# A change to a kernel

A Trainium2 kernel in Tile. Each change is traced through the code before it is run; then its result is given, and at the end why.

## The inputs

From the reference program:

~~~python
D_MODEL = 1024
BATCH = 1
SEQ = 256
DEPTH = 1
GLA_HEADS = 4
GLA_DK = 32
GLA_DV = 64
GLA_GATE_RANK = 16
GLA_TAU = 16.0
GLA_CHUNK = 64
DIFF_HEADS = 4
DIFF_D = 64
DIFF_QBLOCK = 128
RET_HEADS = 4
RET_DK = 64
RET_DV = 64
RET_CHUNK = 128
T5_BUCKETS = 32
T5_MAX_DIST = 128
N_EXPERTS = 32
TOP_K = 4
D_FF = D_MODEL
SWIGLU_LIMIT = 7.0
SWIGLU_ALPHA = 1.702
MOE_BLOCK = 256
PLE_DIM = 256
DEEPNORM_ALPHA = (2 * DEPTH) ** 0.25
DEEPNORM_BETA = (8 * DEPTH) ** -0.25
LN_EPS = 1e-5
HEAD_NORM_EPS = 1e-5
MIX_WIDTH = GLA_HEADS * GLA_DV + DIFF_HEADS * 2 * DIFF_D + RET_HEADS * RET_DV
IN_SPLITS = (GLA_HEADS * GLA_DK, GLA_HEADS * GLA_DK, GLA_HEADS * GLA_DV, GLA_GATE_RANK, GLA_HEADS * GLA_DV,
             DIFF_HEADS * 2 * DIFF_D, DIFF_HEADS * 2 * DIFF_D, DIFF_HEADS * 2 * DIFF_D,
             RET_HEADS * RET_DK, RET_HEADS * RET_DK, RET_HEADS * RET_DV, RET_HEADS * RET_DV)
IN_WIDTH = sum(IN_SPLITS)
kernel_name = "hymba_gla_diff_retnet_moe_deepnorm"
def setup_inputs(seed: int = 0) -> dict:
    key = jax.random.key(seed)
    ks = jax.random.split(key, 24)
    f32 = jnp.float32
    def nrm(k, shape, scale):
        return jax.random.normal(k, shape, f32) * scale
    return {
        "x": nrm(ks[0], (BATCH, SEQ, D_MODEL), 1.0),
        "p": nrm(ks[1], (DEPTH, BATCH, SEQ, PLE_DIM), 1.0),
        "w_in": nrm(ks[2], (DEPTH, D_MODEL, IN_WIDTH), D_MODEL ** -0.5),
        "w_gla_gate": nrm(ks[3], (DEPTH, GLA_GATE_RANK, GLA_HEADS * GLA_DK), GLA_GATE_RANK ** -0.5),
        "b_gla_gate": nrm(ks[4], (DEPTH, GLA_HEADS * GLA_DK), 0.1),
        "gla_norm_g": 1.0 + nrm(ks[5], (DEPTH, GLA_DV), 0.02),
        "diff_lambda": nrm(ks[6], (DEPTH, 4, DIFF_D), 0.1),
        "diff_norm_g": 1.0 + nrm(ks[7], (DEPTH, 2 * DIFF_D), 0.02),
        "w_out": nrm(ks[8], (DEPTH, MIX_WIDTH, D_MODEL), MIX_WIDTH ** -0.5 * DEEPNORM_BETA),
        "rel_bias": nrm(ks[9], (T5_BUCKETS, DIFF_HEADS), 0.5),
        "ln1_g": 1.0 + nrm(ks[10], (DEPTH, D_MODEL), 0.02),
        "ln1_b": nrm(ks[11], (DEPTH, D_MODEL), 0.02),
        "w_router": nrm(ks[12], (DEPTH, D_MODEL, N_EXPERTS), D_MODEL ** -0.5),
        "b_router": nrm(ks[13], (DEPTH, N_EXPERTS), 0.01),
        "w_gate_up": nrm(ks[14], (DEPTH, N_EXPERTS, D_MODEL, 2 * D_FF), D_MODEL ** -0.5),
        "b_gate_up": nrm(ks[15], (DEPTH, N_EXPERTS, 2 * D_FF), 0.01),
        "w_down": nrm(ks[16], (DEPTH, N_EXPERTS, D_FF, D_MODEL), D_FF ** -0.5 * DEEPNORM_BETA),
        "b_down": nrm(ks[17], (DEPTH, N_EXPERTS, D_MODEL), 0.01),
        "w_ple_gate": nrm(ks[18], (DEPTH, D_MODEL, D_MODEL), D_MODEL ** -0.5),
        "b_ple_gate": nrm(ks[19], (DEPTH, D_MODEL), 0.01),
        "w_ple_proj": nrm(ks[20], (DEPTH, PLE_DIM, D_MODEL), PLE_DIM ** -0.5 * DEEPNORM_BETA),
        "ln2_g": 1.0 + nrm(ks[21], (DEPTH, D_MODEL), 0.02),
        "ln2_b": nrm(ks[22], (DEPTH, D_MODEL), 0.02),
    }
def setup_inputs(seed=0):
    import zlib
    import numpy as np
    out = dict(_drawn_inputs(seed))
    spreads = {}
    factors = {'b_gla_gate': 3.85,
     'gla_norm_g': 6.635,
     'diff_norm_g': 3.616,
     'b_router': 3.117,
     'b_gate_up': 8.0,
     'b_down': 8.0,
     'b_ple_gate': 57.266,
     'ln2_g': 7.544,
     'ln2_b': 7.784}
    for name, (base, spread) in spreads.items():
        noise = np.random.default_rng([zlib.crc32(name.encode()), seed]).standard_normal(out[name].shape)
        drawn = base * np.exp(spread * noise) if base else spread * noise
        out[name] = __import__('jax').numpy.asarray(drawn.astype(out[name].dtype))
    for name, factor in factors.items():
        out[name] = (out[name] * factor).astype(out[name].dtype)
    return out
~~~

## The kernel

This version passes the check below. Parts that the changes do not touch are left out, as marked.

~~~python
import math
from contextlib import nullcontext, ExitStack
import numpy as np
import concourse.bass as bass
import concourse.tile as tile
from concourse import mybir
from concourse._compat import with_exitstack
F32 = mybir.dt.float32
F32R = mybir.dt.float32r
BF16 = mybir.dt.bfloat16
I32 = mybir.dt.int32
U32 = mybir.dt.uint32
# ... lines 13 to 17 left out
P = 128
D = 1024
S = 256
NT = S // P
NK = D // P
NE = 32
NSLOT = 64
NOVER = 32
ALPHA = 2.0 ** 0.25
LAM_INIT = 0.2
EPS = 1e-5
NEG = -1.0e30
LEVELS = (256, 128, 64, 32, 16, 8, 4, 2)
RING = 22
# ... lines 32 to 38 stand in the diff
NRUN = NE
C_DEC = 0
C_COS = C_DEC + 1024
C_SIN = C_COS + 256
C_HSEL = C_SIN + 256
C_BIG = C_HSEL + 6
C_ID = 0
C_IOTA = C_ID + 128
C_TRI = C_IOTA + 64
# ... lines 48 to 65 left out
def shape_constants():
    c = np.zeros((P, C_BIG), np.float32)
    lm = np.zeros((P, 7 * 64), np.int32)
    i = np.arange(P)
    lg = np.log1p(-np.exp2(-5.0 - np.arange(4, dtype=np.float64)))
    rel = (np.arange(256)[None, :] - i[:, None]).astype(np.float64)
    dec = np.where(rel[:, None, :] >= 0, np.exp(np.maximum(rel, 0)[:, None, :] * lg[None, :, None]), 0.0) / 8.0
    c[:, C_DEC:C_DEC + 1024] = dec.reshape(P, 1024)
    pos = np.arange(S, dtype=np.float32)
    lin = np.linspace(0.0, 1.0, 32, dtype=np.float32)
    angle = np.repeat(np.float32(1.0) / (np.float32(10000.0) ** lin), 2).astype(np.float32)
    ph = (pos[:, None] * angle).astype(np.float32)
    sgn = np.where(np.arange(64) % 2 == 0, -1.0, 1.0)
    c[:, C_COS:C_COS + 256] = np.tile(np.cos(ph), (1, 2)).T
    c[:, C_SIN:C_SIN + 256] = np.tile(np.sin(ph) * sgn, (1, 2)).T
    for n, b in enumerate(LEVELS[1:]):
        h = b // 2
        t = np.array([q * b + h + r for q in range(P // b) for r in range(h)])
# ... lines 84 to 86 left out
    c[:, C_HSEL:C_HSEL + 4] = (i[:, None] // 32) == np.arange(4)[None, :]
    c[:, C_HSEL + 4:C_HSEL + 6] = (i[:, None] // 32) % 2 == np.arange(2)[None, :]
    s = np.zeros((P, C_SMALL), np.float32)
    s[:, C_ID:C_ID + 128] = np.eye(P)
    s[:, C_IOTA:C_IOTA + 64] = np.arange(1, 65)[None, :]
    s[:, C_TRI:C_TRI + 128] = i[:, None] < i[None, :]
    n = np.arange(256)
    nf = np.maximum(n, 1).astype(np.float32)
    large = 16 + (np.log(nf / np.float32(16)) / np.float32(math.log(8.0)) * np.float32(16)).astype(np.int32)
    buck = np.where(n < 16, n, np.minimum(large, 31))
    s[:32, C_BUCK:C_BUCK + 256] = (np.arange(32)[:, None] == buck[None, :])
    return c, s, lm
def lay_out(inp):
    a = {n: np.asarray(inp[n]) for n in _INS}
    r = np.zeros((P, R_ALL), np.float32)
    r[:, R_LN1G:R_LN1G + 8] = a["ln1_g"][0].reshape(8, P).T
    r[:, R_LN1B:R_LN1B + 8] = a["ln1_b"][0].reshape(8, P).T
    r[:, R_PLEB:R_PLEB + 8] = a["b_ple_gate"][0].reshape(8, P).T
# ... lines 105 to 109 left out
    glr = r[:, R_GLR:R_GLR + 256].reshape(P, 8, 32)
    glr[:, :, :16] = a["w_in"][0, :, 512:528].reshape(8, P, 16).transpose(1, 0, 2)
    r[:, R_GLR:R_GLR + 256] = glr.reshape(P, 256)
    for g in range(4):
        r[32 * g:32 * g + 16, R_GG:R_GG + 128] = a["w_gla_gate"][0]
    r[:, R_WR:R_WR + 256] = a["w_router"][0].reshape(8, P, NE).transpose(1, 0, 2).reshape(P, 256)
    r[0, R_RBROW:R_RBROW + NE] = a["b_router"][0]
    big, small, lmask = shape_constants()
    bgu = a["b_gate_up"][0].reshape(NE, 4, 2, P, 2).transpose(3, 4, 2, 1, 0)
    by_rows = lambda m, n: m.reshape(-1, n, P, m.shape[-1]).transpose(0, 2, 1, 3).reshape(-1, P, n * m.shape[-1])
    cols = lambda m, c, n: by_rows(m[:, c:c + n], m.shape[0] // P)[0]
    halves = lambda m, c: np.concatenate([cols(m, c, P), cols(m, c + P, P)], axis=1)
    w_in, w_last, w_pg, w_pp = a["w_in"][0], a["w_down"][0, NE - 1], a["w_ple_gate"][0], a["w_ple_proj"][0]
    return {
        "x": by_rows(a["x"][0], NT)[0], "xT": by_rows(np.ascontiguousarray(a["x"][0].T), NK)[0],
        "pT": by_rows(np.ascontiguousarray(a["p"][0, 0].T), 2)[0],
        "w_in": np.stack([(cols if c in (O_GO, *NATURAL) else halves)(w_in, c, *([256] if c in (O_GO, *NATURAL) else []))
                          for c in ZORDER]),
# ... lines 128 to 134 stand in the diff
        "ln2": np.concatenate([a["ln2_g"], a["ln2_b"]], axis=1), "big": big, "small": small, "lmask": lmask,
    }
@with_exitstack
def kernel_body(ctx, tc, x, xT_in, pT_in, w_in, w_out, diff_lambda, params, bgu_in, w_gate_up,
                      w_down, w_last, b_down, w_ple_gate, w_ple_proj, ln2, big, small, lmask_in, out, debug=None):
    nc = tc.nc
    dbg = debug or {}
    cp = ctx.enter_context(tc.tile_pool(name="cp", bufs=1))
    ring = ctx.enter_context(tc.tile_pool(name="ring", bufs=1))
# ... lines 144 to 154 left out
    loaded = {}
    def want(key, fn, dtype=F32):
        pending.append((key, fn, dtype))
    def aside(fn):
        pending.append((None, fn, None))
    def pump():
        while pending and (free or pending[0][0] is None):
            key, fn, dtype = pending.pop(0)
            if key is None:
                fn()
# ... lines 165 to 167 left out
            loaded[key] = fn(t)
    def done(key):
        loaded.pop(key)
        free.append(where.pop(key))
        pump()
    def temp(key, dtype=F32, pick=-1):
        t, s = slot_tile(dtype, pick)
        where[key] = s
        loaded[key] = t
        return t
    def retake(old, key, dtype=F32):
        loaded.pop(old)
        free.append(where.pop(old))
        return temp(key, dtype)
    def carve(t, *shapes):
        res, o = [], 0
        for sh in shapes:
            n = int(np.prod(sh))
            v = t[:, o:o + n]
            if len(sh) == 2:
                v = v.rearrange("p (a b) -> p a b", a=sh[0])
            o += n
            res.append(v)
        return res
    def load_cols(c, parts):
        def fn(u):
# ... lines 194 to 197 left out
        return fn
    def load_blocks(src, k):
        def fn(u):
            nc.sync.dma_start(u, src)
            return u.rearrange("p (k c) -> p k c", k=k)
        return fn
    def load_halves(src):
        def fn(u):
            for sl in (slice(0, 1024), slice(1024, 2048)):
                nc.sync.dma_start(u[:, sl], src[:, sl])
            return u.rearrange("p (h c w) -> p c h w", h=2, c=8)
        return fn
    def load_flat(src):
        def fn(u):
            nc.sync.dma_start(u, src)
            return u
        return fn
    def load_bd(u):
        nc.sync.dma_start(u[:NE, :D], b_down[0])
        return u[:NE, :D]
# ... lines 218 to 225 left out
    xT = temp("xT").rearrange("p (k t) -> p k t", k=NK)
    def load_first_cols(u):
        xu = xT.rearrange("p k t -> p (k t)")
        for q in range(4):
            sl = slice(512 * q, 512 * q + 512)
# ... lines 231 to 239 left out
    for i in WORDER:
        want(("wo", i), load_blocks(w_out[i], 2))
    want("xs", load_x)
    aside(lambda: load_third())
    room = {3: "act", 5: "swi", 12: "acc", 24: "out"}
    n_want = RING
    for e in range(NRUN + 1):
        units = []
        if e < NRUN:
            units += [(("gu", e, k), load_flat(w_gate_up[0, e, k * P:(k + 1) * P, :])) for k in range(NK)]
        if e >= 1:
            for i in range(4):
# ... lines 252 to 258 stand in the diff
        if e == BIAS_AT:
            units.insert(0, ("bd", load_bd))
        if e == LN2_AT:
            units.append(("ln2", load_ln2))
        if e in PLE_AT:
            i = PLE_AT.index(e)
            if i == 0:
                units += [("x1T", lambda u: u), ("plt", lambda u: load_pT(u))]
            units.append((("ple", i), load_blocks(w_ple_gate[i], NK)))
        for key, fn in units:
# ... lines 269 to 272 left out
            want(key, fn)
# ... lines 274 to 277 left out
    bgu = cp.tile([P, 2, 8, NE], F32, name="bgu")
    epsc = cp.tile([P, 1], F32, name="epsc")
    onec = cp.tile([P, 1], F32, name="onec")
    ident = ci[:, C_ID:C_ID + 128]
    iota = ci[:, C_IOTA:C_IOTA + 64]
    nc.vector.memset(epsc, EPS)
    nc.vector.memset(onec, 1.0)
    xh = temp("xh", F32R).rearrange("p (k t) -> p k t", k=NK)
    xl = temp("xl", F32R).rearrange("p (k t) -> p k t", k=NK)
# ... lines 287 to 289 left out
    A0, A1, qs, kk = carve(t1u, (4, S), (4, P), (S,), (S,))
    qx, cumL, cumG, lx, nab = carve(t2u, (2, S), (S,), (S,), (S,), (S,))
    df2, ks2, qe2 = carve(t3u, (2, S), (2, S), (2, S))
    gvs, rvs, dvs = carve(t4u, (NT, 256), (NT, 256), (NT, 512))
    brev = t4u[:, 1024:2048].rearrange("p (h n) -> p h n", h=4)
    bias, *qp = carve(t5u, (4, 256), (S,), (S,))
    gog, rgg, *a0s = carve(t6u, (2, S), (2, S), (2, S), (2, S))
    dout = t4u[:, 0:1024].rearrange("p (h t) -> p h t", h=4)
    s2, kt2, on2 = [[q[:, i] for i in range(2)] for q in carve(t7u, (2, 2 * S), (2, S), (2, S))]
    s2 = [q.rearrange("p (m t) -> p m t", m=2) for q in s2]
    s3 = [q.rearrange("p (m t) -> p m t", m=2) for q in carve(t6u[:, 1024:2048], (2 * S,), (2 * S,))]
# ... lines 301 to 309 left out
    lfb, lpr, onesr = carve(t2u[:, 1536:2048], (4, 64), (2, 64), (P,))
    onesr = onesr[0:1]
    glr, sw = carve(t5u[:, 1536:2048], (S,), (S,))
# ... lines 313 to 321 left out
    def load_third():
        nc.sync.dma_start(bgu, bgu_in.rearrange("p (m n e) -> p m n e", m=2, n=8))
    pump()
    def keep_warm(n, warm, n_cols=512):
        pwm = ps.tile([P, 512], F32, name="pwm", tag="s", bufs=4)
        for _ in range(n):
            nc.tensor.matmul(pwm[:, :n_cols], warm, warm[:, None, :].to_broadcast([P, n_cols // P, P]), start=True, stop=True)
# ... lines 329 to 332 left out
    for h in range(4):
        sl = slice(2 * h, 2 * h + 2)
        nc.scalar.copy(xh[:, sl, :], xT[:, sl, :])
        nc.vector.tensor_tensor(xl[:, sl, :], xT[:, sl, :], xh[:, sl, :].bitcast(F32), op=ALU.subtract)
    def ps_z(name):
        return ps.tile([P, 512], F32, name=name, tag="z", bufs=4)
    def ps_s(name):
        return ps.tile([P, 512], F32, name=name, tag="s", bufs=4)
    nsplit = [0]
    def split(half):
# ... lines 343 to 346 left out
        nc.scalar.copy(wh, half)
        nc.vector.tensor_tensor(wl, half, wh.bitcast(F32), op=ALU.subtract)
        return wh, wl
    def z_transposed(c):
        u = loaded["z", c].rearrange("p (j k c) -> p j k c", j=2, k=NK)
        pz = ps_z("pzt").rearrange("p (j t) -> p j t", j=2)
        parts = [split(u[:, j]) for j in range(2)]
        done(("z", c))
        for j, (wh, wl) in enumerate(parts):
            for k in range(NK):
                nc.tensor.matmul(pz[:, j, :], wh[:, k, :], xh[:, k, :], start=k == 0, stop=False)
                nc.tensor.matmul(pz[:, j, :], wh[:, k, :], xl[:, k, :], start=False, stop=False)
            for k in range(NK):
                nc.tensor.matmul(pz[:, j, :], wl[:, k, :], xh[:, k, :], start=False, stop=k == NK - 1)
        return pz
    def z_natural(c, o):
        u = loaded["z", c].rearrange("p (k c) -> p k c", k=NK)
        pz = [ps_z("pzn")[:, :256] for _ in range(NT)]
        parts = [split(u[:, 4 * h:4 * h + 4, :]) for h in range(2)]
        done(("z", c))
        for h, (wh, wl) in enumerate(parts):
            for t in range(NT):
                sl = slice(t * P, (t + 1) * P)
# ... lines 370 to 374 left out
        for t in range(NT):
            nc.scalar.copy(o[:, t, :], pz[t])
    def z_unsplit(c):
        u = loaded["z", c].rearrange("p (k c) -> p k c", k=NK)
        pz = [ps_z("pzu")[:, :S] for _ in range(2)]
        for k in range(NK):
            for j in range(2):
                nc.tensor.matmul(pz[j], u[:, k, j * P:(j + 1) * P], xT[:, k, :], start=k == 0, stop=k == NK - 1)
# ... lines 383 to 394 left out
    pgl = ps_s("pgl")
    for k in range(NK):
# ... lines 397 to 401 left out
    pb = ps_s("pb")
# ... lines 403 to 407 left out
    nc.scalar.copy(bext[:, 127:383], pb[:4, :256])
# ... lines 409 to 416 left out
    pga = ps_s("pga")
# ... lines 418 to 423 left out
    nc.vector.scalar_tensor_tensor(lx, nab, -1.0 / 16.0, lx, op0=ALU.mult, op1=ALU.add)
# ... lines 425 to 427 left out
    nc.vector.tensor_tensor_scan(cumL, reset, lx, 0.0, op0=ALU.mult, op1=ALU.add)
    nc.vector.tensor_tensor_scan(cumG, onec.to_broadcast([P, S]), lx, 0.0, op0=ALU.mult, op1=ALU.add)
# ... lines 430 to 433 left out
    pd = ps_s("pd")
# ... lines 435 to 438 left out
    for t, a in ((0, A0), (1, A1)):
        for h in range(4):
            nc.vector.tensor_scalar(a[:, h, :P], ident, dgs[:, t * 4 + h:t * 4 + h + 1], None, op0=ALU.mult)
    def gla_level(n):
# ... lines 443 to 446 left out
        df, ks = df2[:, n % 2, :], ks2[:, n % 2, :]
        dv = df.rearrange("p (n b) -> p n b", b=b)
        nc.vector.tensor_tensor(dv, cv, cv[:, :, hb - 1:hb].to_broadcast([P, S // b, b]), op=ALU.subtract)
        nc.scalar.activation(dv[:, :, :hb], dv[:, :, :hb], AF.Exp, scale=-1.0)
        nc.scalar.activation(dv[:, :, hb:], dv[:, :, hb:], AF.Exp)
        nc.vector.tensor_tensor(ks, kk, df, op=ALU.mult)
        qe = qe2[:, n % 2, :].rearrange("p (h n b) -> p h n b", h=2, b=hb)
        nc.vector.tensor_tensor(qe, qx.rearrange("p h (n b) -> p h n b", b=b)[:, :, :, hb:],
                                dv[:, None, :, hb:].to_broadcast([P, 2, S // b, hb]), op=ALU.mult)
        qf = qe.rearrange("p h n b -> p h (n b)")
        pl = [ps_s("pl") for _ in range(2)]
        rows = [slice(0, 64), slice(64, 128)]
        if b == 256:
            for p, r in enumerate(rows):
                nc.tensor.matmul(pl[p][:, :S], ks[r, :P], qf[r], start=True, stop=True)
            for p in range(2):
                nc.scalar.copy(A0[:, 2 * p:2 * p + 2, P:], pl[p][:, :S].rearrange("p (h t) -> p h t", h=2))
            return
        for t in range(NT):
            for p, r in enumerate(rows):
                nc.tensor.matmul(pl[p][:, t * P:(t + 1) * P], ks[r, t * P:(t + 1) * P], qf[r, :, t * 64:(t + 1) * 64],
                                 start=True, stop=True)
        msk = lmask[:, (n - 1) * 64:n * 64].rearrange("p (n b) -> p n b", b=hb)
        for t, a in ((0, A0), (1, A1)):
            for p in range(2):
                nc.vector.copy_predicated(
                    a[:, 2 * p:2 * p + 2, :P].rearrange("p h (n b) -> p h n b", b=b)[:, :, :, hb:],
                    msk[:, None].to_broadcast([P, 2, P // b, hb]),
# ... lines 475 to 477 left out
    nc.vector.tensor_reduce(ls, lpr, axis=AX.X, op=ALU.add)
# ... lines 479 to 490 left out
    def split_mixed(i):
        v = (gog, dout[:, 0:2], dout[:, 2:4], rgg)[i]
        mh, ml = mix[i]
        ins = nc.scalar.copy(mh, v)
# ... lines 495 to 503 left out
    def diff_start(h, qz, kz):
        q, kt = qp[h % 2], a1s[:, h % 2]
        nc.scalar.activation(q, qz, AF.Copy, scale=0.125)
        nc.scalar.copy(kt, kz)
        pS = dS[h] = [ps_s("pS") for _ in range(2)]
        for t in range(NT):
            nk = (t + 1) * P
            for m in range(2):
                r = slice(m * 64, (m + 1) * 64)
                nc.tensor.matmul(pS[m][:, t * P:t * P + nk], q[r, t * P:(t + 1) * P], kt[r, :nk], start=True, stop=True)
    def diff_softmax(h, t):
        nk = (t + 1) * P
        s = turn3()
        for m in range(2):
            nc.vector.tensor_tensor(s[:, m, :nk], dS[h][m][:, t * P:t * P + nk], bias[:, h, S - nk:], op=ALU.add)
# ... lines 519 to 528 left out
        nc.vector.scalar_tensor_tensor(s[:, 0, :nk], s[:, 0, :nk], sm[:, 0:1], s[:, 1, :nk],
                                       op0=ALU.mult, op1=ALU.add)
# ... lines 531 to 554 left out
    def head_norm(o, po, blk, gcol):
# ... lines 556 to 558 left out
        nc.tensor.matmul(pm[:, :S], blk, sq, start=True, stop=True)
# ... lines 560 to 564 left out
    def diff_out(*heads):
        pos = {}
        for h in heads:
            a = aT[h].rearrange("p (a b) -> p a b", a=3)
            po = pos[h] = ps_s("po")
            nc.tensor.matmul(po[:, :S], dvs[:, 0, h * P:(h + 1) * P], a[:, 0:2, :], start=True, stop=False)
            nc.tensor.matmul(po[:, P:S], dvs[:, 1, h * P:(h + 1) * P], a[:, 2, :], start=False, stop=True)
        for h in heads:
            head_norm(dout[:, h, :], pos[h][:, :S], blk128, difg)
    def pair_out(v, a0, a1, pr, gcol, gate):
        po = ps_s("po")
# ... lines 576 to 582 left out
        nc.vector.tensor_tensor(gate[:, pr, :], gate[:, pr, :], o, op=ALU.mult)
# ... lines 584 to 590 left out
    for pr in range(2):
        rkt = turn(kt2)
        rotate(pk[:, pr, :], rkt)
        pa = [ps_s("pa") for _ in range(2)]
        for n0, n1, c in ((0, P, 0), (P, S, P)):
            for j in range(2):
                r = slice(j * 64, (j + 1) * 64)
# ... lines 598 to 610 left out
    wrt = par[:, R_WR:R_WR + 256].rearrange("p (k e) -> p k e", k=NK)
    prb = ps_s("prb")
    for k in range(NK):
        nc.tensor.matmul(prb[:1, :NE], par[:, R_LN1B + k:R_LN1B + k + 1], wrt[:, k, :], start=k == 0, stop=k == NK - 1)
    rbr = mp.tile([1, NE], F32, name="rbr")
    nc.vector.tensor_tensor(rbr, prb[:1, :NE], par[0:1, R_RBROW:R_RBROW + NE], op=ALU.add)
    nc.vector.tensor_tensor(wrt, wrt, par[:, R_LN1G:R_LN1G + NK, None].to_broadcast([P, NK, NE]), op=ALU.mult)
    nc.gpsimd.memset(onesr, 1.0)
    prs = ps_s("prs")
    for k in range(NK):
        nc.tensor.matmul(prs[:, :NE], blk128, wrt[:, k, :], start=k == 0, stop=k == NK - 1)
# ... lines 622 to 672 left out
    nc.vector.tensor_reduce(quarters, ident.rearrange("p (g e) -> p e g", g=4), axis=AX.X, op=ALU.add)
    pw = {}
    for t in range(NT):
        for nb in range(2):
            pw[t, nb] = ps_z("pw")
    def project(t, nb, i, kk_, first, last):
        wh, wl = parts[i][kk_]
        mh, ml = mix[i]
        sl = slice(nb * 512, (nb + 1) * 512)
        tk = slice(t * P, (t + 1) * P)
# ... lines 683 to 700 left out
    xnh = cp.tile([P, NT, D], F32R, name="xnh")
    xnl = cp.tile([P, NT, D], F32R, name="xnl")
    identr = cp.tile([P, P], F32R, name="identr")
    nc.scalar.copy(identr, ident)
    def residual(t, nb):
        sl = slice(nb * 512, (nb + 1) * 512)
        nc.vector.scalar_tensor_tensor(xs[:, t, sl], xs[:, t, sl], ALPHA, pw[t, nb], op0=ALU.mult, op1=ALU.add)
# ... lines 708 to 710 left out
    halves = (sr[:, 0:2], sr[:, 2:4], a1s, yT)
    def turn_half(t, nb):
        pt = ps_z("ptx").rearrange("p (k c) -> p k c", k=4)
        v = halves[2 * t + nb].rearrange("p a (b c) -> p (a b) c", b=2)
        for k in range(4):
            tr = nc.tensor.transpose(pt[:, k, :], xs[:, t, (4 * nb + k) * P:(4 * nb + k + 1) * P], ident)
        ev = nc.vector.tensor_copy(v, pt) if t and nb else nc.scalar.copy(v, pt)
        xnT[t, nb] = v
        return tr, ev
    def logits(t, nb):
        tk = slice(t * P, (t + 1) * P)
# ... lines 722 to 724 left out
        if nb:
            (nc.vector.tensor_copy if t else nc.scalar.copy)(lgT[:, tk], plt[t][:, :P])
    def choose(t):
# ... lines 728 to 730 left out
        nc.vector.scalar_tensor_tensor(lt, rsc[:, 0, :], mv[:, 0:1], plg[:, t * NE:(t + 1) * NE],
                                       op0=ALU.mult, op1=ALU.add)
        nc.vector.scalar_tensor_tensor(lt, lt, mv[:, 1:2], rsc[:, 1, :], op0=ALU.mult, op1=ALU.add)
# ... lines 734 to 739 left out
    def normalise(t, mv):
        nmr = mp.tile([P, 1], F32, name="nmr", tag="nmr", bufs=2)
        nc.vector.scalar_tensor_tensor(nmr, mv[:, 0:1], -1.0, mv[:, 1:2], op0=ALU.mult, op1=ALU.mult)
        for nb in range(2):
            sl = slice(nb * 512, (nb + 1) * 512)
            nc.scalar.activation(xs[:, t, sl], xs[:, t, sl], AF.Identity, scale=mv[:, 1:2], bias=nmr)
    parts = {}
    for n, i in enumerate(WORDER):
        u = loaded["wo", i]
# ... lines 749 to 766 left out
    xs = loaded["xs"]
    st = [mp.tile([P, 2, 6], F32, name=f"st1{t}") for t in range(NT)]
    prt = ps_s("prt")
    plt = [ps_s("plt") for _ in range(NT)]
    plg, ppos, pcn = prt[:, 0:2 * NE], prt[:, 2 * NE:4 * NE], prt[:, 4 * NE:5 * NE]
    for t in range(NT):
        for nb in range(2):
# ... lines 774 to 777 left out
        for nb in range(2):
# ... lines 779 to 797 left out
    nc.vector.scalar_tensor_tensor(posm.rearrange("p t e -> p (t e)"), ppos, 1.0, mb.rearrange("p t e -> p (t e)"),
                                   op0=ALU.add, op1=ALU.mult)
    nc.tensor.matmul(pcn, ones, mb[:, 0, :], start=True, stop=False)
    nc.tensor.matmul(pcn, ones, mb[:, 1, :], start=False, stop=True)
    keep_warm(NWARM, ident[:, 0:64].bitcast(BF16), 256)
    def gates():
# ... lines 804 to 812 left out
        nc.vector.tensor_reduce(sx, ex, axis=AX.X, op=ALU.add)
        nc.vector.reciprocal(sx, sx)
        nc.vector.tensor_tensor(G, ex, sx[:, :, None].to_broadcast([P, NT, NE]), op=ALU.mult)
# ... lines 816 to 818 left out
    ep = ctx.enter_context(tc.tile_pool(name="ep", bufs=1))
    rm = {}
    placed = [None]
    xe = ep.tile([P, NK, 4 * NSLOT], F32, name="xe")
    def bind(e):
        if e == 2:
            rm["yh"], rm["yl"] = carve(loaded["out"], (D,), (D,))
            return
        if e == 1:
            rm["yacc"] = loaded["acc"].rearrange("p (t d) -> p t d", t=NT)
            nc.gpsimd.memset(loaded["acc"], 0.0)
# ... lines 830 to 836 stand in the diff
    def affine_evac(o, pg, k, on_vector=0):
        gcol, bcol = par[:, R_LN1G + k:R_LN1G + k + 1], par[:, R_LN1B + k:R_LN1B + k + 1]
        if on_vector:
            nc.vector.tensor_scalar(o, pg, gcol, bcol, op0=ALU.mult, op1=ALU.add)
        else:
            nc.scalar.activation(o, pg, AF.Identity, scale=gcol, bias=bcol)
    def affine_transposed():
        x1T = loaded["x1T"].rearrange("p (k t) -> p k t", k=NK)
        for t in range(NT):
            for q in range(2):
                pt = ps_s("ptx")
                for k in range(4):
                    ch = slice((4 * q + k) * P, (4 * q + k + 1) * P)
# ... lines 850 to 858 left out
    def size_of(g):
        return min(4, NRUN - first_of(g)) if g else 2
    def onehots(g):
        n = size_of(g)
        Pm = ep.tile([P, NT, n, NSLOT], F32R, name="Pm", tag="Pm", bufs=1)
        sh = [P, NT, n, NSLOT]
        placed[0] = nc.vector.tensor_tensor(Pm, iota[:, None, None, :NSLOT].to_broadcast(sh),
                                            posm[:, :, first_of(g):first_of(g) + n, None].to_broadcast(sh),
                                            op=ALU.is_equal)
        return Pm
    def gather(g, Pm):
        n = size_of(g) * NSLOT
        w = 4 if g == 0 else 2
        for q in range(NK // w):
            pg = ps_s("pgx").rearrange("p (k s) -> p k s", k=w)
            for j in range(w):
                ch = slice((w * q + j) * P, (w * q + j + 1) * P)
# ... lines 876 to 884 left out
    def split_stream():
        for t in range(NT):
            nc.scalar.copy(xnh[:, t], xn[:, t])
            nc.vector.tensor_tensor(xnl[:, t], xn[:, t], xnh[:, t].bitcast(F32), op=ALU.subtract)
        done("xs")
    def gather_gates(g, Pm):
        o = 2 * g - first_of(group(2 * g))
        Cm = ep.tile([P, NT, 2, NSLOT], F32, name="Cm", tag="Cm", bufs=1)
        nc.vector.tensor_tensor(Cm, Pm[:, :, o:o + 2].bitcast(F32),
                                G[:, :, 2 * g:2 * g + 2, None].to_broadcast([P, NT, 2, NSLOT]), op=ALU.mult)
        pct = ps_s("pct")
        for t in range(NT):
            nc.tensor.transpose(pct[:, t * P:(t + 1) * P], Cm[:, t].rearrange("p e s -> p (e s)"), ident)
        if 2 * g + 2 == NRUN:
            CT = ep.tile([P, S], F32, name="CT")
            nc.vector.tensor_copy(CT, pct[:, :S])
            return CT
        PT = ep.tile([P, S], F32R, name="PT", tag="PT", bufs=2)
        gate = ep.tile([P, 1], F32, name="gate", tag="gate", bufs=2)
        nc.vector.tensor_scalar(PT, pct[:, :S], 0.0, None, op0=ALU.is_gt)
        nc.vector.tensor_reduce(gate, pct[:, :S], axis=AX.X, op=ALU.add)
        return PT, gate
    def swiglu(act, g, sg, pg, pu, bgu, e):
        sh = list(act.shape)
        bg, bu = (bgu[:, m, :, e:e + 1].to_broadcast(sh) for m in range(2))
        nc.vector.tensor_tensor(g, pg, bg, op=ALU.add)
        nc.vector.tensor_scalar(g, g, 7.0, None, op0=ALU.min)
        nc.scalar.activation(sg, g, AF.Sigmoid, scale=1.702)
        nc.vector.tensor_tensor(act, pu, bu, op=ALU.add)
# ... lines 914 to 927 stand in the diff
            sl = slice(nb * 512, (nb + 1) * 512)
            nc.scalar.activation(yh[:, sl], y[:, sl], AF.Copy, scale=gate)
            nc.vector.scalar_tensor_tensor(yl[:, sl], y[:, sl], gate, yh[:, sl].bitcast(F32),
                                           op0=ALU.mult, op1=ALU.subtract)
        return yh, yl
    def combine_pair(PT, ys):
        yacc = rm["yacc"]
        for t in range(NT):
            for nb in range(2):
                sl = slice(nb * 512, (nb + 1) * 512)
                pcb = ps_s("pcb")
                for i, v in enumerate(ys):
                    nc.tensor.matmul(pcb, PT[:, t * P:(t + 1) * P], v[:, sl], start=i == 0, stop=i == 1)
                nc.vector.tensor_tensor(yacc[:, t, sl], yacc[:, t, sl], pcb, op=ALU.add)
    def expert_up(e, pgu=None, ks=range(NK)):
        c0 = (e - first_of(group(e))) * NSLOT
        pgu = pgu or [ps_z("pgu") for _ in range(2)]
        for k in ks:
            w = loaded["gu", e, k]
            for b in range(2):
                for hf in range(2):
                    nc.tensor.matmul(pgu[b][hf * 64:(hf + 1) * 64, :], xe[:, k, c0:c0 + NSLOT],
                                     w[:, b * 1024 + hf * 512:b * 1024 + (hf + 1) * 512],
                                     start=k == 0, stop=k == NK - 1)
            done(("gu", e, k))
        return pgu
    def expert_evac(pgu):
        gs = rm["gs"]
        nc.scalar.copy(gs[:, 0, :], pgu[0])
        nc.vector.tensor_copy(gs[:, 1, :], pgu[1])
    def expert_act(e):
        gs = rm["gs"]
        pT = [ps_s("ptg"), ps_s("ptu")]
        for m in range(2):
            for j in range(2):
                for b in range(2):
                    n = (j * 2 + b) * 128
                    nc.tensor.transpose(pT[m][:, n:n + 128], gs[:, b, j * 256 + m:j * 256 + m + 255:2], ident)
        act = rm["act"][e % 2]
        v = [q.rearrange("p (n s) -> p n s", n=8) for q in pT]
        swiglu(act, rm["g"], rm["sg"], v[0], v[1], bgu, e)
        return act
    def expert_down(e, act, y):
        py = ps_s("py")
        for f in range(8):
            blk, j = f // 2, f % 2
            w = loaded["dn", e, f // 2]
            for nb in range(2):
                nc.tensor.matmul(py[nb * 64:(nb + 1) * 64, :], act[:, j * 4 + blk, :],
                                 w[:, f % 2, nb * 512:(nb + 1) * 512], start=f == 0, stop=f == 7)
            if f % 2:
                done(("dn", e, f // 2))
        r = (e % 2) * 64
        nc.scalar.copy(y[r:r + 64, 0:512], py[0:64, :])
        nc.vector.tensor_copy(y[r:r + 64, 512:1024], py[64:128, :])
    def over_onehot(pos, tag="Pr"):
        Po = ep.tile([P, NT, NOVER], F32R, name=tag, tag=tag)
        onehot(Po, pos)
        return Po
    def over_gather(Po):
        px = ps_s("pox").rearrange("p (k s) -> p k s", s=64)
        for k in range(NK):
            for t in range(NT):
                for i, v in enumerate((xnh, xnl)):
                    nc.tensor.matmul(px[:, k, :NOVER], v[:, t, k * P:(k + 1) * P], Po[:, t, :],
                                     start=t + i == 0, stop=t + i == NT)
        xo = ep.tile([P, NK, NOVER], F32, name="xo", tag="xo")
        for k in range(NK):
# ... lines 996 to 1017 stand in the diff
        for m in range(2):
            for j in range(2):
                n = (m * 2 + j) * 128
                nc.tensor.transpose(pT[:, n:n + 128], gs[:, j * 256 + m:j * 256 + m + 255:2], ident)
        v = pT.rearrange("p (m n s) -> p m n s", m=2, n=8)
        go, sgo = (ep.tile([P, 8, NOVER], F32, name=n, tag=n) for n in ("go", "sgo"))
        swiglu(act, go, sgo, v[:, 0], v[:, 1], bgu, e)
    def over_down(act, weight, CTo):
        py = ps_s("pyo")
        for f in range(8):
            blk, j = f // 2, f % 2
# ... lines 1029 to 1043 stand in the diff
        nc.vector.tensor_scalar(po, posm[:, :, e], float(NSLOT), None, op0=ALU.subtract)
        return po
    def load_count(c, engines=mybir.ALL_ENGINES):
        ins, vals = nc.values_load_multi_w_load_instructions(
            c, engines=engines, min_val=0, max_val=S,
            skip_runtime_bounds_check_because="a sum of 256 zeros and ones")
        for i in ins:
            tc.keep_in_program_order(i)
        return vals[0]
    def general():
        n_max = load_count(cnt[0:1, NE:NE + 1])
        with tc.If(n_max > NSLOT + NOVER):
            gp = ep.tile([P, 2, NT, NE], F32, name="gp")
            gsf = rm["gs"].rearrange("p a b -> p (a b)")
            gb, tmp = (gsf[:, i * 512:(i + 1) * 512].rearrange("p (m n e) -> p m n e", m=2, n=8) for i in range(2))
            wst = [rm["y"][:, i * 512:(i + 1) * 512] for i in range(2)]
            gc = ep.tile([1, NE], I32, name="gc")
            nc.vector.tensor_scalar(gp[:, 0], posm, float(NSLOT + NOVER), None, op0=ALU.subtract)
            nc.vector.tensor_copy(gp[:, 1], G)
            nc.vector.tensor_copy(gb, bgu)
            nc.vector.tensor_copy(gc, cnt[:, :NE])
            with tc.For_i(0, NRUN, 1) as ie:
                n = load_count(gc[0:1, 0:1])
                pos = ep.tile([P, NT], F32, name="opos", tag="opos", bufs=3)
                nc.vector.tensor_copy(pos, gp[:, 0, :, 0])
                with tc.If(n > NSLOT + NOVER):
                    with tc.For_i(0, (n - (NSLOT + 1)) // NOVER, 1):
                        def up(k, b):
                            w = wst[b % 2]
                            nc.gpsimd.dma_start(w, w_gate_up[0, bass.ds(ie, 1), k * P:(k + 1) * P,
                                                           b * 512:(b + 1) * 512].squeeze(0))
                            return w
                        def down(f, q):
                            w = wst[q % 2][:, :256]
                            nc.gpsimd.dma_start(w, w_down[bass.ds(ie, 1), f // 2, :,
# ... lines 1079 to 1085 stand in the diff
                    v = tl.rearrange("p a b e -> p (a b) e")
                    m = tmp.rearrange("p a b e -> p (a b) e")[:, :v.shape[1], :]
                    nc.vector.tensor_copy(m, v)
                    nc.vector.tensor_copy(v[:, :, :NE - 1], m[:, :, 1:])
                ti = ep.tile([1, NE], I32, name="gti")
                nc.vector.tensor_copy(ti, gc)
                nc.vector.tensor_copy(gc[:, :NE - 1], ti[:, 1:])
    def load_pT(u):
        pT, w0, w1, sg = carve(u, (2, S), (2, 256), (2, 256), (2, S))
        nc.sync.dma_start(pT.rearrange("p k t -> p (k t)"), pT_in)
        return pT, (w0, w1), sg
    def load_proj(i):
        nc.sync.dma_start(loaded["plt"][1][i % 2].rearrange("p k c -> p (k c)"), w_ple_proj[i])
    def ple(i, x1T):
        w = loaded["ple", i]
        pT, wps, sg = loaded["plt"]
        wp = wps[i % 2]
        pg = ps_z("pleg").rearrange("p (j t) -> p j t", j=2)
        pj = ps_z("plej").rearrange("p (j t) -> p j t", j=2)
        for j in range(2):
            sl = slice(j * P, (j + 1) * P)
            for k in range(NK):
                nc.tensor.matmul(pg[:, j, :], w[:, k, sl], x1T[:, k, :], start=k == 0, stop=k == NK - 1)
# ... lines 1109 to 1113 left out
        nc.vector.scalar_tensor_tensor(sg, x1T[:, 2 * i:2 * i + 2, :], ALPHA, sg, op0=ALU.mult, op1=ALU.add)
    def ple_add(i):
        sg = loaded["plt"][2]
        pt = ps_s("plet").rearrange("p (t c) -> p t c", t=NT)
        for t in range(NT):
            for j in range(2):
                nc.tensor.transpose(pt[:, t, j * P:(j + 1) * P], sg[:, j, t * P:(t + 1) * P], ident)
        ysl = rm["yacc"][:, :, i * 256:(i + 1) * 256]
        nc.vector.tensor_tensor(ysl, ysl, pt, op=ALU.add)
    def output_bias():
        bd, yacc = loaded["bd"], rm["yacc"]
        GT = ep.tile([NE, S], F32, name="GT", tag="xo")
        pgt = ps_s("pgt")
        for t in range(NT):
            nc.tensor.transpose(pgt[:NE, t * P:(t + 1) * P], G[:, t, :], ident)
        nc.vector.tensor_copy(GT, pgt[:NE, :S])
        for t in range(NT):
            for nb in range(2):
                sl = slice(nb * 512, (nb + 1) * 512)
                pb = ps_s("pbd")
                nc.tensor.matmul(pb, GT[:, t * P:(t + 1) * P], bd[:, sl], start=True, stop=True)
                nc.vector.tensor_tensor(yacc[:, t, sl], yacc[:, t, sl], pb, op=ALU.add)
        done("bd")
    def broadcast_ln2():
        u = loaded["ln2"]
        ones2 = ep.tile([1, P], F32, name="ones2", tag="xo")
        nc.vector.memset(ones2, 1.0)
        for q in range(4):
            sl = slice(q * 512, (q + 1) * 512)
            pl = ps_s("pl2")
            nc.tensor.matmul(pl, ones2, u[0:1, sl], start=True, stop=True)
            nc.scalar.copy(u[:, sl], pl)
# ... lines 1146 to 1148 left out
    n_of, gates_of = {}, {}
    gs_of, act_of, ov_of = {}, {}, {}
    weighed = None
    def count(e):
        n_of[e] = load_count(cnt[0:1, e:e + 1], COMPUTE)
    with tc.issue_after(placed[0].ins):
        gates()
    tc.keep_in_program_order(nc.scalar.preload_act_table_set("sigmoid_and_others"))
    if "G" in dbg:
        nc.gpsimd.dma_start(dbg["G"], G)
    count(0)
    ov_of[0] = over_pos(0)
    hot_o = over_onehot(ov_of[0])
    embedded = None
# ... lines 1163 to 1170 stand in the diff
            count(e + 1)
            ov_of[e + 1] = over_pos(e + 1)
            hot_o = over_onehot(ov_of[e + 1])
        if e == 1:
            act_of[0] = expert_act(0)
        if e < NRUN and e % 2 == 0:
            gates_of[e // 2] = gather_gates(e // 2, hot)
        if weighed:
            combine_pair(*weighed)
            weighed = None
        if embedded is not None:
            ple_add(embedded)
            if embedded == 3:
                done("plt")
# ... lines 1185 to 1190 stand in the diff
            bind(e)
        if e == 0:
            expert_evac(gs_of.pop(e))
            split_stream()
        if e + 1 < NRUN and group(e + 1) != group(e):
            hot = onehots(group(e + 1))
            gather(group(e + 1), hot)
        if e >= 1:
            pos, acto = ov_of.pop(e - 1)
            with tc.If(n_of.pop(e - 1) > NSLOT):
                over_down(acto, dn_part(e - 1), over_scatter(pos, G[:, :, e - 1]))
        if e == GENERAL_AT:
            general()
        if e == LN2_AT + 1:
            broadcast_ln2()
        if e >= 1:
            f = e - 1
            if f % 2 == 0:
                y = rm["y"]
            if f == NRUN - 1:
                break
            expert_down(f, act_of.pop(f), y)
        if e == NRUN - 1:
            expert_up(e, gs_of[e], range(NK // 2, NK))
        if 0 < e < NRUN:
            expert_evac(gs_of.pop(e))
            act_of[e] = expert_act(e)
        if e == NRUN - 1:
            tc.keep_in_program_order(nc.scalar.preload_act_table_set("natural_log_exp_and_others"))
        if e >= 1 and f % 2 == 1:
            PT, gate = gates_of.pop(f // 2)
            weighed = PT, weigh(gate, y)
        if e in PLE_AT:
            i = PLE_AT.index(e)
            if i == 0:
                x1T = affine_transposed()
            ple(i, x1T)
            embedded = i
            if i == 3:
                done("x1T")
    f = NRUN - 1
    act = act_of.pop(f)
# ... lines 1233 to 1258 stand in the diff
        if i + 1 < len(blocks):
            last_down(*blocks[i + 1])
        last_combine(i, c0, n)
    mvs = [layer_norm_scale(stt[t], ep) for t in range(NT)]
    for t in range(NT):
        for nb in range(2):
            sl = slice(nb * 512, (nb + 1) * 512)
            nc.vector.scalar_tensor_tensor(yacc[:, t, sl], yacc[:, t, sl], mvs[t][:, 0:1], l2t[:, 0, sl],
                                           op0=ALU.subtract, op1=ALU.mult)
            nc.vector.scalar_tensor_tensor(yacc[:, t, sl], yacc[:, t, sl], mvs[t][:, 1:2], l2t[:, 1, sl],
                                           op0=ALU.mult, op1=ALU.add)
            nc.sync.dma_start(out[0, t * P:(t + 1) * P, sl], yacc[:, t, sl])
# ... lines 1271 to 1273 left out
def kernel(**inputs):
# ... lines 1275 to 1278 left out
    for name, a in lay_out(inputs).items():
        a = np.ascontiguousarray(a)
# ... lines 1281 to 1283 left out
    o = nc.dram_tensor("out_0_dram", (1, S, D), F32, kind="ExternalOutput").ap()
# ... lines 1285 to 1288 left out
~~~

## The check

Each version is built for the chip and then run in the instruction-level simulator with its race detector on. The run must end, and the outputs must be finite and agree with the reference within bounds. A version can fail by a data race, a semaphore race, a deadlock, NaN or inf, wrong values, a read of memory that it has not written, or a refusal by the build. The simulator fills memory that was never written with NaN and refuses most reads of bytes that still belong to an earlier tile. Tile gives a tile its slot at its first write; tiles of one tag take their slots in the order in which the code first writes them, while other ready work may be reordered; a deadlock over slots is found when the kernel is built.

## Change 1, to the kernel above

~~~diff
--- before.py
+++ after.py
@@ -32,7 +32,7 @@
 NWARM = 30
 BIG = 3.0e38
 BIAS_AT = 3
-LN2_AT = 27
+LN2_AT = 15
 WORDER = (0, 3, 1, 2)
 PLE_AT = (9, 10, 11, 12)
 GENERAL_AT = 19
@@ -128,7 +128,8 @@
         "w_out": by_rows(a["w_out"][0], 2),
         "diff_lambda": a["diff_lambda"], "params": r, "bgu": bgu.reshape(P, 512),
         "w_gate_up": a["w_gate_up"], "w_down": np.stack([by_rows(w, 2) for w in a["w_down"][0]]),
-        "w_last": np.stack([cols(w_last, 256 * i, 256) for i in range(3)] + [halves(w_last, 768)]),
+        "w_last": np.stack([*cols(w_last, 0, 512).reshape(P, 2, 2048).transpose(1, 0, 2), cols(w_last, 512, 256),
+                            halves(w_last, 768)]),
         "b_down": a["b_down"],
         "w_ple_gate": np.stack([cols(w_pg, 256 * i, 256) for i in range(4)]),
         "w_ple_proj": np.stack([cols(w_pp, 256 * i, 256) for i in range(4)]),
@@ -252,7 +253,7 @@
                 if e < NRUN:
                     fn = load_blocks(w_down[e - 1, i], 2)
                 else:
-                    fn = load_halves(w_last[i]) if i == 3 else load_blocks(w_last[i], NK)
+                    fn = load_halves(w_last[i]) if i == 3 else load_blocks(w_last[i], 4 if i < 2 else NK)
                 units.append((("dn", e - 1, i), fn))
         if e == NRUN - 1:
             units = units[:4] + units[8:] + units[4:8]
@@ -830,7 +831,7 @@
             return
         rm["gs"], *rm["act"] = carve(loaded["act"], (2, 512), (8, NSLOT), (8, NSLOT))
         rm["g"], rm["sg"], rm["y"] = carve(loaded["swi"], (8, NSLOT), (8, NSLOT), (D,))
-        rm["yo"] = loaded["swi"][:, :D]
+        rm["yo"], rm["CTo"], rm["Po"] = carve(loaded["swi"], (256,), (S,), (NT, 4 * NOVER))
     def onehot(o, pos, eng=nc.vector):
         for t in range(NT):
             eng.tensor_scalar(o[:, t], iota[:, :o.shape[-1]], pos[:, t:t + 1], None, op0=ALU.is_equal)
@@ -914,14 +915,6 @@
         nc.vector.tensor_scalar(act, act, 7.0, -7.0, op0=ALU.min, op1=ALU.max)
         nc.vector.scalar_tensor_tensor(act, act, 1.0, g, op0=ALU.add, op1=ALU.mult)
         nc.vector.tensor_tensor(act, act, sg, op=ALU.mult)
-    def combine(CTp, y):
-        yacc = rm["yacc"]
-        for t in range(NT):
-            for nb in range(2):
-                sl = slice(nb * 512, (nb + 1) * 512)
-                pcb = ps_s("pcb")
-                nc.tensor.matmul(pcb, CTp[:, t * P:(t + 1) * P], y[:, sl], start=True, stop=True)
-                nc.vector.tensor_tensor(yacc[:, t, sl], yacc[:, t, sl], pcb, op=ALU.add)
     def weigh(gate, y):
         yh, yl = rm["yh"], rm["yl"]
         for nb in range(2):
@@ -996,22 +989,22 @@
             affine_evac(xo[:, k, :], px[:, k, :NOVER], k)
         return xo
     def over_scatter(pos, gate):
-        Po = ep.tile([P, NT, NOVER], F32, name="Po", tag="Po")
-        onehot(Po, pos)
-        for t in range(NT):
-            nc.vector.tensor_scalar(Po[:, t, :], Po[:, t, :], gate[:, t:t + 1], None, op0=ALU.mult)
+        Po = rm["Po"].rearrange("p t (q s) -> p t q s", q=4)
+        for t in range(NT):
+            nc.vector.tensor_scalar(Po[:, t], iota[:, None, :NOVER].to_broadcast([P, 4, NOVER]), pos[:, t:t + 1],
+                                    gate[:, t:t + 1], op0=ALU.is_equal, op1=ALU.mult)
         pct = ps_s("poc")
         for t in range(NT):
-            nc.tensor.transpose(pct[:NOVER, t * P:(t + 1) * P], Po[:, t, :], ident)
-        CTo = ep.tile([NOVER, S], F32, name="CTo", tag="xo")
-        nc.vector.tensor_copy(CTo, pct[:NOVER, :S])
+            nc.tensor.transpose(pct[:, t * P:(t + 1) * P], Po[:, t].rearrange("p q s -> p (q s)"), ident)
+        CTo = rm["CTo"]
+        nc.vector.tensor_copy(CTo, pct[:, :S])
         return CTo
-    def over_up(act, xo, weight, bgu, e):
-        pgu = ps_z("pgo")
-        for k in range(NK):
+    def over_up(pgu, xo, weight, ks):
+        for k in ks:
             for b in range(4):
                 nc.tensor.matmul(pgu[b * 32:(b + 1) * 32, :], xo[:, k, :], weight(k, b),
                                  start=k == 0, stop=k == NK - 1, tile_position=(0, b * 32))
+    def over_act(act, pgu, bgu, e):
         gs = ep.tile([P, 512], F32, name="gso", tag="gso")
         nc.scalar.copy(gs, pgu)
         pT = ps_s("pto")
@@ -1029,15 +1022,24 @@
             for q in range(4):
                 nc.tensor.matmul(py[q * 32:(q + 1) * 32, :256], act[:, j * 4 + blk, :], weight(f, q),
                                  start=f == 0, stop=f == 7, tile_position=(0, q * 32))
-        yo = rm["yo"][:NOVER]
-        for q in range(4):
-            nc.vector.tensor_copy(yo[:, q * 256:(q + 1) * 256], py[q * 32:(q + 1) * 32, :256])
-        combine(CTo, yo)
+        yo = rm["yo"]
+        nc.scalar.copy(yo, py[:, :256])
+        yacc = rm["yacc"]
+        for t in range(NT):
+            pcb = [ps_s("pcbo") for _ in range(2)]
+            for q in range(4):
+                r = slice(q * 32, (q + 1) * 32)
+                nc.tensor.matmul(pcb[q // 2][:, q % 2 * 256:(q % 2 + 1) * 256], CTo[r, t * P:(t + 1) * P], yo[r],
+                                 start=True, stop=True, tile_position=(q * 32, 0))
+            for nb in range(2):
+                sl = slice(nb * 512, (nb + 1) * 512)
+                nc.vector.tensor_tensor(yacc[:, t, sl], yacc[:, t, sl], pcb[nb], op=ALU.add)
     def gu_part(e):
         return lambda k, b: loaded["gu", e, k][:, b * 512:(b + 1) * 512]
     def dn_part(e):
         if e == NRUN - 1:
-            return lambda f, q: loaded["dn", e, q][:, f, :]
+            return lambda f, q: loaded["dn", e, q if q > 1 else f // 4][:, f if q > 1 else f % 4,
+                                                                       *([] if q > 1 else [slice(q * 256, (q + 1) * 256)])]
         return lambda f, q: loaded["dn", e, f // 2][:, f % 2, q * 256:(q + 1) * 256]
     def over_pos(e):
         po = ep.tile([P, NT], F32, name="opos", tag="opos", bufs=3)
@@ -1079,7 +1081,9 @@
                                                         (f % 2) * 1024 + q * 256:(f % 2) * 1024 + (q + 1) * 256].squeeze(0))
                             return w
                         acto = ep.tile([P, 8, NOVER], F32, name="acto", tag="acto", bufs=2)
-                        over_up(acto, over_gather(over_onehot(pos, "Pg")), up, gb, 0)
+                        pgo = ps_z("pgo")
+                        over_up(pgo, over_gather(over_onehot(pos, "Pg")), up, range(NK))
+                        over_act(acto, pgo, gb, 0)
                         over_down(acto, down, over_scatter(pos, gp[:, 1, :, 0]))
                         nc.vector.tensor_scalar(pos, pos, float(NOVER), None, op0=ALU.subtract)
                 for tl in (gp, gb):
@@ -1163,8 +1167,10 @@
     for e in range(NRUN + 1):
         if e < NRUN:
             acto = ep.tile([P, 8, NOVER], F32, name="acto", tag="acto", bufs=2)
+            pgo = ps_z("pgo")
             with tc.If(n_of[e] > NSLOT):
-                over_up(acto, over_gather(hot_o), gu_part(e), bgu, e)
+                xo = over_gather(hot_o)
+                over_up(pgo, xo, gu_part(e), range(NK // 2))
             ov_of[e] = (ov_of[e], acto)
             gs_of[e] = expert_up(e, None, range(2 if e == 1 else NK // 2))
         if e + 1 < NRUN:
@@ -1185,6 +1191,10 @@
             embedded = None
         if e == BIAS_AT:
             output_bias()
+        if e < NRUN:
+            with tc.If(n_of[e] > NSLOT):
+                over_up(pgo, xo, gu_part(e), range(NK // 2, NK))
+                over_act(acto, pgo, bgu, e)
         if e < NRUN - 1:
             expert_up(e, gs_of[e], range(2 if e == 1 else NK // 2, NK))
         if e < 3:
@@ -1233,26 +1243,26 @@
     l2t = loaded["ln2"].rearrange("p (a d) -> p a d", a=2)
     yacc = rm["yacc"]
     CTl = gates_of.pop(f // 2)
-    blocks = [(0, 256), (256, 256), (512, 256), (768, 128), (896, 128)]
+    blocks = [(0, 512), (512, 256), (768, 128), (896, 128)]
     stt = [ep.tile([P, len(blocks), 6], F32, name=f"st{t}") for t in range(NT)]
     def last_down(c0, n):
-        w, h = loaded["dn", f, c0 // 256], n // 2
-        w = w[:, :, c0 % 256 // P] if n == P else w
+        h = n // 2
         py = ps_z("pyl")
         for c in range(8):
             blk, j = c // 2, c % 2
+            w = loaded["dn", f, c // 4 if n == 512 else c0 // 256]
+            w = w[:, c % 4] if n == 512 else w[:, c] if n == 256 else w[:, c, c0 % 256 // P]
             for hf in range(2):
-                nc.tensor.matmul(py[hf * 64:(hf + 1) * 64, :h], act[:, j * 4 + blk, :],
-                                 w[:, c, hf * h:(hf + 1) * h], start=c == 0, stop=c == 7)
+                nc.tensor.matmul(py[hf * 64:(hf + 1) * 64, :h], act[:, j * 4 + blk, :], w[:, hf * h:(hf + 1) * h],
+                                 start=c == 0, stop=c == 7)
         nc.scalar.copy(y[64:128, c0:c0 + h], py[0:64, :h])
         nc.vector.tensor_copy(y[64:128, c0 + h:c0 + n], py[64:128, :h])
     def last_combine(i, c0, n):
         sl = slice(c0, c0 + n)
-        pcb = ps_s("pcbl").rearrange("p (t c) -> p t c", t=NT)
-        for t in range(NT):
-            nc.tensor.matmul(pcb[:, t, :n], CTl[:, t * P:(t + 1) * P], y[:, sl], start=True, stop=True)
-        nc.vector.tensor_tensor(yacc[:, :, sl], yacc[:, :, sl], pcb[:, :, :n], op=ALU.add)
-        for t in range(NT):
+        pcb = [ps_s("pcbl") for _ in range(NT)]
+        for t in range(NT):
+            nc.tensor.matmul(pcb[t][:, :n], CTl[:, t * P:(t + 1) * P], y[:, sl], start=True, stop=True)
+            nc.vector.tensor_tensor(yacc[:, t, sl], yacc[:, t, sl], pcb[t][:, :n], op=ALU.add)
             nc.vector.bn_stats(stt[t][:, i, :], yacc[:, t, sl])
     last_down(*blocks[0])
     for i, (c0, n) in enumerate(blocks):
~~~

### Trace

**Step 1. The diff, hunk by hunk.**
- `LN2_AT` 27 to 15: `ln2` is queued in the ring at e=15 and `broadcast_ln2()` runs at trip 16.
- `w_last`: slices 0 and 1 become two row halves of columns 0..511. Slices 2 and 3 keep 256 columns each.
- Load: `load_blocks(w_last[i], 4 if i < 2 else NK)`.
- `bind`: `yo`, `CTo`, `Po` are carved from the `swi` slot.
- `combine` is removed.
- `over_scatter`: the one-hot is written four times over, transposed to 128 rows, and `CTo` leaves tag `xo`.
- `over_up` is split from `over_act`; `pgu` and a `k` range are passed in.
- `over_down`: one evacuation, then four K=32 matmuls per `t` into two `pcbo` banks.
- `dn_part`: the last expert's indices change.
- `general`: `pgo` is allocated there.
- Main loop: a first `If` (gather and k 0..3), then a second `If` (k 4..7 and `over_act`) after `output_bias`.
- Tail: blocks become 512, 256, 128, 128, with one `pcbl` bank per `t`.

**Step 2. The last expert's layout.** `cols(w_last, 0, 512)` is [128, 8·512] = [128, 4096]. `reshape(P, 2, 2048).transpose(1, 0, 2)` gives two [128, 2048] pieces: row blocks 0..3 and 4..7, each 512 wide. As `[p, 4, 512]`, `last_down` at c=5 reads tile 1, row 1. For n=256, c0=512 selects tile 2; for n=128, c0=768 and 896 both select tile 3, halves 0 and 1. In `dn_part`, f=6, q=1 gives tile 1, row 2, columns 256..511, and q=3 gives tile 3, `[:, f]`. All of these agree with the host layout.

**Step 3. The `swi` carve.** `yo` is columns 0..255, `CTo` 256..511, `Po` 512..767, a total of 768 of 2048. `g` is 0..511, `sg` 512..1023, `y` 1024..2047. Does the overlap with `g` and `sg` lose data? They are views of one tile, so Tile orders the accesses. `expert_act(e-1)` has finished reading `g` and `sg` before trip e's `over_scatter` in program order, and `expert_act(e)` rewrites them after `over_down`. `bind(0)` creates the names before the first use at e=1. The values survive.

**Step 4. `over_scatter`.** `tensor_scalar` takes `iota` as [P, 4, 32], with `pos[:, t:t+1]` and `gate[:, t:t+1]`, both F32; the Trainium skill's VectorE page asks only that two per-partition scalars share a dtype. Output `Po[:, t]` is [P, 4, 32]. The transpose writes 128 rows of `pct`, and all 128 rows of `CTo` are copied. Row q·32+s holds slot s, as the matmul slices need.

**Step 5. The z banks.** Per trip the tag takes `pgo`, `pgu`, `pgu`, and on four trips `pleg` and `plej`, with four slots. `pgo` lives until `over_act`, and `pgu` until `expert_evac`. At most three are held when `ple` begins to add its two, by which point `pgo` and both `pgu` can be freed. At trip 19 `general()` adds its own `pgo` beside two live `pgu`, a total of three. Four slots suffice.

**Step 6. The weights under the split.** At e=5, the first `If` reads `gu` 0..3 before `expert_up` calls `done` on them. The second reads 4..7 before `expert_up(e, gs_of[e], range(... NK // 2, NK))`. At e=1 the earlier `expert_up` frees only 0 and 1, which the second `If` does not read. At e=31 the later half comes after `expert_down`. No weight is popped early.

**Step 7. Row tiles in `over_down`.** For t=0, q=0 writes `pcb[0][:, 0:256]` with `tile_position=(0, 0)`, and q=1 writes `pcb[0][:, 256:512]` with `(32, 0)`. These are different row tiles, one bank, all four quadrants. Does queue order keep them apart? The Trainium skill's PSUM page states that TensorE writes from different row tiles of one tiling mode into one bank × quadrant collide, with an error at four or more columns. Nothing in the loop separates q=0 from q=1, or q=2 from q=3. `gla_level` writes `pl[p]`, one tile per row group; this code does not. This is a bank-conflict hazard whenever an expert's count exceeds 64. It occurs only at run time and depends on the routing.

**Step 8. The lifetime of `xo`.** `over_gather` does `xo = ep.tile([P, NK, NOVER], F32, name="xo", tag="xo")`, and the pool is `tc.tile_pool(name="ep", bufs=1)`: one slot. Formerly the gather and all of `over_up` stood in one `If`, so `xo` died there. Now `xo` is written in the first `If` and last read in the second. Which other tiles of the tag are first written between them?
- `CTo` no longer has the tag.
- `ones2` (trip 16) comes from `broadcast_ln2`, which stands after the second `If`.
- `GT = ep.tile([NE, S], F32, name="GT", tag="xo")` comes from `output_bias`.

The printed order at the end of this region is `if e == BIAS_AT: output_bias()`, then the second `If`. `BIAS_AT = 3`.

**Step 9. Trip 3 by hand.** At trips 0, 1 and 2, nothing of tag `xo` is written between the two `If`s, so the slot returns each time. At trip 3:
1. The first `If` writes `xo_3` into the only slot and reads it for k 0..3.
2. `output_bias` transposes G into `pgt`, then `nc.vector.tensor_copy(GT, pgt[:NE, :S])` needs the slot of tag `xo`.
3. That slot is released only after the last accessor of `xo_3`, which is `over_up(pgo, xo, gu_part(e), range(NK // 2, NK))` in the second `If`.

Can the scheduler move the second `If` ahead of the copy? That block also calls `over_act`, whose `pT = ps_s("pto")` is of tag `s`. `output_bias` first writes four `pb = ps_s("pbd")` tiles of tag `s` earlier in the code, and first writes of one tag keep code order. Each `pbd` matmul reads `GT`. The `If` is scheduled as a unit, so its reads of `xo_3` cannot be lifted out past `pto`.

The cycle is: `GT` copy → release of `xo_3` → second `If` → `pto` after the `pbd` writes → `GT`. Every edge is fixed when the kernel is built; no expert count enters, because both `If` bodies are traced whatever the run does.

**Step 10. The remaining places.** In `last_combine`, `pcb[t][:, :n]` reaches 512 F32, exactly one bank, and two are held against four `s` slots. The `ln2` slot is held about 12 trips longer; the exact ring occupancy depends on left-out lines, so nothing is claimed from it.

**Step 11. Weighing.** Two faults stand. The shared `pcbo` bank needs an overflowing expert and a run. The `xo` slot held across `output_bias` at trip 3 closes a wait cycle at build time on any input, so it is met first. The forecast is a deadlock over slots, found while the kernel is built.

Verdict before the run: it deadlocks (chance of passing: 4 in 100).

### Result

The version deadlocked.

~~~text
DeadlockException: Deadlock detected!
Tile opos_2831 (needed by I-2832, InstTensorScalarPtr from kernel.py::1046) is waiting for a slot of tag 'opos' (without tag= or offset=, a tile's tag is its name) of pool 'ep' (bufs=3); all of that tag's slots are held by opos_1938, opos_2270, opos_2539.
Tile Pm_4311 (needed by I-4312, InstTensorTensor from kernel.py::866) is waiting for a slot of tag 'Pm' (without tag= or offset=, a tile's tag is its name) of pool 'ep' (bufs=1); all of that tag's slots are held by Pm_3179.
Tile Cm_3425 (needed by I-3426, InstTensorTensor from kernel.py::894) is waiting for a slot of tag 'Cm' (without tag= or offset=, a tile's tag is its name) of pool 'ep' (bufs=1); all of that tag's slots are held by Cm_2836.
Tile GT_2560 (needed by I-2564, InstTensorCopy from kernel.py::1133) is waiting for a slot of tag 'xo' of pool 'ep' (bufs=1); all of that tag's slots are held by xo_2483.
Tile u93_2577 (needed by I-2578, InstDMACopy from kernel.py::202) is waiting for a slot of tag 'slot11' of pool 'ring' (bufs=1); all of that tag's slots are held by u69_2009.
Tile u94_2616 (needed by I-2617, InstDMACopy from kernel.py::202) is waiting for a slot of tag 'slot18' of pool 'ring' (bufs=1); all of that tag's slots are held by u75_2149.
Tile u95_2622 (needed by I-2623, InstDMACopy from kernel.py::202) is waiting for a slot of tag 'slot17' of pool 'ring' (bufs=1); all of that tag's slots are held by u76_2155.
Tile u96_2628 (needed by I-2629, InstDMACopy from kernel.py::213) is waiting for a slot of tag 'slot9' of pool 'ring' (bufs=1); all of that tag's slots are held by u77_2245.
Tile u97_2634 (needed by I-2635, InstDMACopy from kernel.py::213) is waiting for a slot of tag 'slot7' of pool 'ring' (bufs=1); all of that tag's slots are held by u78_2251.
Tile u98_2698 (needed by I-2699, InstDMACopy from kernel.py::213) is waiting for a slot of tag 'slot0' of pool 'ring' (bufs=1); all of that tag's slots are held by u79_2257.
[cut]
~~~

## Trying a fix

Steps 8 and 9 found this fault. In the message, `GT_2560` waits for tag 'xo', whose one slot is held by `xo_2483`; the second `If` releases it. That `If` must precede `output_bias()`; this order needs no further slot. Other listed waits likely follow; the list is cut.

~~~diff
--- before.py
+++ after.py
@@ -1190,10 +1190,10 @@
                 done("plt")
             embedded = None
-        if e == BIAS_AT:
-            output_bias()
         if e < NRUN:
             with tc.If(n_of[e] > NSLOT):
                 over_up(pgo, xo, gu_part(e), range(NK // 2, NK))
                 over_act(acto, pgo, bgu, e)
+        if e == BIAS_AT:
+            output_bias()
         if e < NRUN - 1:
             expert_up(e, gs_of[e], range(2 if e == 1 else NK // 2, NK))
~~~

At trip 3 `xo` is now last read before `GT` is written, and `pto` precedes the `pbd` tiles, so the cycle is gone. `ones2` and `general()` already follow the second `If`. No space is added, and `gu` 4..7 are still freed afterwards. The shared `pcbo` banks of step 7 remain a risk if an expert exceeds 64 and the check sees that collision; a pass is more likely. Chance of passing: 80 in 100.

The patched version failed with a data race.

~~~text
PsumBankConflict: PSUM bank conflict (core 0): PE WRITE(pcbo_9692) and the earlier PE WRITE(pcbo_9692) both use PSUM bank 3, partitions 0-31, and nothing orders them: the earlier instruction is PE instruction #3014 and engine PE is only synchronized with PE instructions through #3013. PSUM collision: two Tensor Engine matmuls from different row tiles (stationary operands at SBUF partitions 0 and 32, tiling mode 32x128) write the same PSUM bank quadrant (partitions 0-127 and 0-127) without ordering. The PE array runs different row tiles of one tiling mode concurrently; on trn2 this is NRT error 1004 (PSUM_COLLISION) at 4 or more fp32 columns per matmul and silently wrong sums at 1-2 columns. Order the two with a semaphore wait, or put them on different banks. (neuron-cc's scheduler fences such pairs, in a pass concourse does not run; Tile serializes the accesses to each PSUM bank.)
[cut]
~~~

### A second try, on top of the first

The first try's deadlock is gone; the fault of step 7, which it hid, now shows. The printed conflict, before the cut, names two PE writes to `pcbo_9692` in bank 3, from stationary operands at partitions 0 and 32. In `over_down`, `pcb[q // 2]` puts q=0 (`CTo[0:32]`) and q=1 (`CTo[32:64]`) into one bank. Each writes 128 partitions by 256 columns; disjoint columns do not help. Only queue order stands between them, and q=2 and q=3 (`CTo[64:96]`, `CTo[96:128]`) repeat the slip in `pcb[1]`. The change's four K=32 matmuls set it off. Each row tile needs its own PSUM tile; allocating it per q and adding its 256 columns at once also makes every reuse of a slot wait for the reader. The replicated `CTo` and single evacuation remain.

~~~diff
--- before.py
+++ after.py
@@ -1027,12 +1027,11 @@
         yacc = rm["yacc"]
         for t in range(NT):
-            pcb = [ps_s("pcbo") for _ in range(2)]
             for q in range(4):
                 r = slice(q * 32, (q + 1) * 32)
-                nc.tensor.matmul(pcb[q // 2][:, q % 2 * 256:(q % 2 + 1) * 256], CTo[r, t * P:(t + 1) * P], yo[r],
+                sl = slice(q * 256, (q + 1) * 256)
+                pcb = ps_s("pcbo")[:, :256]
+                nc.tensor.matmul(pcb, CTo[r, t * P:(t + 1) * P], yo[r],
                                  start=True, stop=True, tile_position=(q * 32, 0))
-            for nb in range(2):
-                sl = slice(nb * 512, (nb + 1) * 512)
-                nc.vector.tensor_tensor(yacc[:, t, sl], yacc[:, t, sl], pcb[nb], op=ALU.add)
+                nc.vector.tensor_tensor(yacc[:, t, sl], yacc[:, t, sl], pcb, op=ALU.add)
     def gu_part(e):
         return lambda k, b: loaded["gu", e, k][:, b * 512:(b + 1) * 512]
~~~

Four row tiles now land in four `s` banks. The fifth `pcbo` tile, for t=1, can enter a bank only after the add that read its last holder, so PE is ordered there too. Each tile dies at its own add, so four slots suffice; SBUF use is unchanged, with eight adds in place of four. The first conflict may have hidden a later fault, in the tail or the values, but the traced indices agree. Chance of passing: 86 in 100.

The patched version passed the check.

The run confirms that both faults are gone under the check; the patched version was not run on a chip. The patch cures them. It keeps the split `If`s and replicated `CTo`, but gives up two 512-column adds per `t` for four of 256. "Four row tiles now land in four `s` banks" is not assured: a later q may reuse a bank, ordered behind its add. No other printed place needs mending.

## Why change 1 failed

First writes of one tag follow code order, and a slot returns after its holder's last use; a cycle of such waits stops the build, by the checker's rule. Before the change, gather and all of `over_up` stood in one `If` ahead of `output_bias()`.

The second rule is the chip's: different row tiles of one tiling mode may not write one bank × quadrant unordered, and Tile gives two TensorE writes into one tile queue order only. Formerly `combine` gave each matmul its own `pcb` tile.

On a chip. The build stops while the instructions are being ordered, so no program exists and nothing reaches a chip.

The trace in hindsight. The forecast was right. Steps 8 and 9 decided it and hold. The message settles the slot and its holder; that `pto` keeps the second `If` back stays likely, since no printed line of the message names it. Step 7's second fault was real: the next run met it once the build went through, and step 11 had the order of the two right. Step 4's "both F32" for the gate operand rests on the unprinted declaration of `G`.

To carry over. When a block is split in two and a tile now lives across the gap in the last free slot of its tag, list every tile of that tag first written between the halves, and check whether the second half waits for those writers, through another tag or through data. Where matmuls of different row tiles of one tiling mode would write one bank and quadrant with only queue order between them, give each row tile its own PSUM tile or order the writes.
